# Warm-up matmuls on the tensor engine at the start of the second layer

A Trainium2 kernel in raw Bass, reviewed for correctness before it was run.

## The reference

~~~python
import math
import jax, jax.numpy as jnp
from jax import lax
import numpy as np
D_MODEL = 1024
BATCH = 1
SEQ = 128
DEPTH = 2
DEC_BATCH = 1
DEC_SEQ = 128
PAST_LEN = 128
GRID_W = 64
HEAD_DIM = 64
ROPE_THETA = 10000.0
ROPE_FREQS = HEAD_DIM // 4
Q_BLOCK = 128
RMS_EPS = 1e-6
N_EVEN = (DEPTH + 1) // 2
N_ODD = DEPTH // 2
A_Q_HEADS = 8
A_KV_HEADS = 2
A_GROUP = A_Q_HEADS // A_KV_HEADS
B_HEADS = 4
B_V_DIM = 2 * HEAD_DIM
A_Q_W = A_Q_HEADS * HEAD_DIM
A_KV_W = A_KV_HEADS * HEAD_DIM
B_QK_W = B_HEADS * 2 * HEAD_DIM
B_V_W = B_HEADS * B_V_DIM
AB_IN = A_Q_W + 2 * A_KV_W + 2 * B_QK_W + B_V_W
AB_OUT = A_Q_W + B_V_W
AB_SPLITS = (A_Q_W, A_Q_W + A_KV_W, A_Q_W + 2 * A_KV_W, A_Q_W + 2 * A_KV_W + B_QK_W,
             A_Q_W + 2 * A_KV_W + 2 * B_QK_W)
C_HEADS = 16
C_WIDTH = C_HEADS * HEAD_DIM
NA_ROWS = 8
NA_COLS = 16
N_EXPERTS = 16
N_GROUPS = 4
EXPERTS_PER_GROUP = N_EXPERTS // N_GROUPS
TOP_K = 2
D_EXPERT = 1024
kernel_name = 'hybrid_diffusion_prefix_step'
F32 = jnp.float32
def _rmsnorm(x, g):
    xf = x.astype(F32)
    y = xf * lax.rsqrt(jnp.mean(xf * xf, axis=-1, keepdims=True) + RMS_EPS)
    return (y * g.astype(F32)).astype(x.dtype)
def _modulation(cond, w, b):
    m = jax.nn.silu(cond) @ w + b
    return tuple(t[:, None, :] for t in jnp.split(m, 6, axis=-1))
def _adaln(x, g, shift, scale):
    return _rmsnorm(x, g) * (1.0 + scale) + shift
def _axial_rope(x):
    seq = x.shape[1]
    pos = jnp.arange(seq, dtype=jnp.int32)
    rows = (pos // GRID_W).astype(F32)
    cols = (pos % GRID_W).astype(F32)
    inv = ROPE_THETA ** (-jnp.arange(ROPE_FREQS, dtype=F32) / ROPE_FREQS)
    def rot(xa, p):
        ang = p[:, None] * inv[None, :]
        ang = jnp.concatenate([ang, ang], axis=-1)[None, :, None, :]
        x1, x2 = jnp.split(xa.astype(F32), 2, axis=-1)
        return xa.astype(F32) * jnp.cos(ang) + jnp.concatenate([-x2, x1], axis=-1) * jnp.sin(ang)
    half = HEAD_DIM // 2
    out = jnp.concatenate([rot(x[..., :half], rows), rot(x[..., half:], cols)], axis=-1)
    return out.astype(x.dtype)
def _blocks(x):
    b, s = x.shape[:2]
    return jnp.moveaxis(x.reshape(b, s // Q_BLOCK, Q_BLOCK, *x.shape[2:]), 1, 0)
def _unblocks(y):
    nb, b, qb = y.shape[:3]
    return jnp.moveaxis(y, 0, 1).reshape(b, nb * qb, *y.shape[3:])
def _gqa_attend(q, k, v):
    scale = HEAD_DIM ** -0.5
    def one(qb):
        s = jnp.einsum('bqhgd,bkhd->bhgqk', qb, k).astype(F32) * scale
        p = jax.nn.softmax(s, axis=-1).astype(v.dtype)
        return jnp.einsum('bhgqk,bkhd->bqhgd', p, v)
    return _unblocks(lax.map(one, _blocks(q)))
def _diff_attend(q1, q2, k1, k2, v, lam):
    scale = HEAD_DIM ** -0.5
    def one(qs):
        qb1, qb2 = qs
        p1 = jax.nn.softmax(jnp.einsum('bqhd,bkhd->bhqk', qb1, k1).astype(F32) * scale, axis=-1)
        p2 = jax.nn.softmax(jnp.einsum('bqhd,bkhd->bhqk', qb2, k2).astype(F32) * scale, axis=-1)
        a = (p1 - lam * p2).astype(v.dtype)
        return jnp.einsum('bhqk,bkhe->bqhe', a, v)
    return _unblocks(lax.map(one, (_blocks(q1), _blocks(q2))))
def _diff_lambda(lq1, lk1, lq2, lk2, lam_init):
    return (jnp.exp(jnp.sum(lq1.astype(F32) * lk1.astype(F32)))
            - jnp.exp(jnp.sum(lq2.astype(F32) * lk2.astype(F32))) + lam_init)
def _ab_project(h, w_in, aqn, akn, bqn, bkn, rope):
    b, s, _ = h.shape
    aq, ak, av, bq, bk, bv = jnp.split(h @ w_in, list(AB_SPLITS), axis=-1)
    aq = _rmsnorm(aq.reshape(b, s, A_Q_HEADS, HEAD_DIM), aqn)
    ak = _rmsnorm(ak.reshape(b, s, A_KV_HEADS, HEAD_DIM), akn)
    av = av.reshape(b, s, A_KV_HEADS, HEAD_DIM)
    bq = _rmsnorm(bq.reshape(b, s, 2 * B_HEADS, HEAD_DIM), bqn)
    bk = _rmsnorm(bk.reshape(b, s, 2 * B_HEADS, HEAD_DIM), bkn)
    bv = bv.reshape(b, s, B_HEADS, B_V_DIM)
    if rope:
        aq, ak, bq, bk = _axial_rope(aq), _axial_rope(ak), _axial_rope(bq), _axial_rope(bk)
    bq = bq.reshape(b, s, B_HEADS, 2, HEAD_DIM)
    bk = bk.reshape(b, s, B_HEADS, 2, HEAD_DIM)
    return aq, ak, av, bq, bk, bv
def _ab_mix(aq, ak, av, bq, bk, bv, lam, lam_init, subln, w_out):
    b, s = aq.shape[:2]
    oa = _gqa_attend(aq.reshape(b, s, A_KV_HEADS, A_GROUP, HEAD_DIM), ak, av).reshape(b, s, A_Q_W)
    ob = _diff_attend(bq[..., 0, :], bq[..., 1, :], bk[..., 0, :], bk[..., 1, :], bv, lam)
    ob = (_rmsnorm(ob, subln) * (1.0 - lam_init)).reshape(b, s, B_V_W)
    return jnp.concatenate([oa, ob], axis=-1) @ w_out
def _c_project(h, w_in, qn, kn):
    b, s, _ = h.shape
    q, k, v = jnp.split(h @ w_in, 3, axis=-1)
    q = _rmsnorm(q.reshape(b, s, C_HEADS, HEAD_DIM), qn)
    k = _rmsnorm(k.reshape(b, s, C_HEADS, HEAD_DIM), kn)
    return q, k, v.reshape(b, s, C_HEADS, HEAD_DIM)
def _na_attend(q, k, v, ctx_k, ctx_v, rpb):
    b, seq, h, d = q.shape
    rows = seq // GRID_W
    kh = min(NA_ROWS, rows)
    t = ctx_k.shape[1]
    qg = q.reshape(b, rows, GRID_W, h, d)
    r = jnp.arange(rows)
    row_start = jnp.clip(r - kh // 2, 0, rows - kh)
    row_idx = row_start[:, None] + jnp.arange(kh)[None, :]
    kw = k.reshape(b, rows, GRID_W, h, d)[:, row_idx].reshape(b, rows, kh * GRID_W, h, d)
    vw = v.reshape(b, rows, GRID_W, h, d)[:, row_idx].reshape(b, rows, kh * GRID_W, h, d)
    cols = jnp.arange(GRID_W)
    col_start = jnp.clip(cols - NA_COLS // 2, 0, GRID_W - NA_COLS)
    col_in = (cols[None, :] >= col_start[:, None]) & (cols[None, :] < col_start[:, None] + NA_COLS)
    mask = jnp.broadcast_to(col_in[:, None, :], (GRID_W, kh, GRID_W)).reshape(GRID_W, kh * GRID_W)
    row_off = row_idx - r[:, None]
    col_off = jnp.clip(cols[None, :] - cols[:, None], -(NA_COLS - 1), NA_COLS - 1)
    bias = rpb[:, row_off[:, :, None, None] + (NA_ROWS - 1), col_off[None, None, :, :] + (NA_COLS - 1)]
    bias = bias.transpose(1, 0, 3, 2, 4).reshape(rows, h, GRID_W, kh * GRID_W).astype(F32)
    scale = HEAD_DIM ** -0.5
    s_lat = jnp.einsum('brqhd,brkhd->brhqk', qg, kw).astype(F32) * scale + bias[None]
    s_lat = jnp.where(mask, s_lat, -jnp.inf)
    s_ctx = jnp.einsum('brqhd,bkhd->brhqk', qg, ctx_k).astype(F32) * scale
    p = jax.nn.softmax(jnp.concatenate([s_ctx, s_lat], axis=-1), axis=-1).astype(v.dtype)
    o = (jnp.einsum('brhqk,bkhd->brqhd', p[..., :t], ctx_v)
         + jnp.einsum('brhqk,brkhd->brqhd', p[..., t:], vw))
    return o.reshape(b, seq, h * d)
def _moe(h, w_router, b_router, w_gate, w_up, w_down):
    b, s, d = h.shape
    n = h.reshape(b * s, d)
    scores = jax.nn.softmax(n.astype(F32) @ w_router.astype(F32), axis=-1)
    sel = scores + b_router.astype(F32)
    grp = lax.top_k(sel.reshape(-1, N_GROUPS, EXPERTS_PER_GROUP), TOP_K)[0].sum(-1)
    best = jnp.argmax(grp, axis=-1)
    in_group = (jnp.arange(N_EXPERTS) // EXPERTS_PER_GROUP)[None, :] == best[:, None]
    _, idx = lax.top_k(jnp.where(in_group, sel, -jnp.inf), TOP_K)
    w = jnp.take_along_axis(scores, idx, axis=-1)
    w = w / jnp.sum(w, axis=-1, keepdims=True)
    gates = jnp.sum(jax.nn.one_hot(idx, N_EXPERTS, dtype=F32) * w[..., None], axis=1)
    hid = jax.nn.silu(jnp.einsum('nd,edf->enf', n, w_gate)) * jnp.einsum('nd,edf->enf', n, w_up)
    hid = hid * gates.T[:, :, None].astype(hid.dtype)
    return jnp.einsum('enf,efd->nd', hid, w_down).reshape(b, s, d)
def setup_inputs(seed: int = 0) -> dict:
    key = jax.random.key(seed)
    ks = iter(jax.random.split(key, 40))
    def nrm(shape, scale=1.0):
        return jax.random.normal(next(ks), shape, jnp.float32) * scale
    def gain(shape):
        return 1.0 + nrm(shape, 0.02)
    D = D_MODEL
    return {
        'x_prompt': nrm((BATCH, SEQ, D)),
        'x_sample': nrm((DEC_BATCH, DEC_SEQ, D)),
        'cache_a_k': nrm((DEC_BATCH, N_EVEN, PAST_LEN, A_KV_HEADS, HEAD_DIM)),
        'cache_a_v': nrm((DEC_BATCH, N_EVEN, PAST_LEN, A_KV_HEADS, HEAD_DIM)),
        'cache_b_k': nrm((DEC_BATCH, N_EVEN, PAST_LEN, B_HEADS, 2, HEAD_DIM)),
        'cache_b_v': nrm((DEC_BATCH, N_EVEN, PAST_LEN, B_HEADS, B_V_DIM)),
        'cache_c_k': nrm((DEC_BATCH, N_ODD, PAST_LEN, C_HEADS, HEAD_DIM)),
        'cache_c_v': nrm((DEC_BATCH, N_ODD, PAST_LEN, C_HEADS, HEAD_DIM)),
        'c': nrm((DEC_BATCH, D)),
        'c_ctx': nrm((D,)),
        'w_mod': nrm((DEPTH, D, 6 * D), 0.5 * D ** -0.5),
        'b_mod': nrm((DEPTH, 6 * D), 0.02),
        'norm_mix': gain((DEPTH, D)),
        'norm_ffn': gain((DEPTH, D)),
        'w_in_ab': nrm((N_EVEN, D, AB_IN), D ** -0.5),
        'w_out_ab': nrm((N_EVEN, AB_OUT, D), AB_OUT ** -0.5),
        'a_q_norm': gain((N_EVEN, HEAD_DIM)),
        'a_k_norm': gain((N_EVEN, HEAD_DIM)),
        'b_q_norm': gain((N_EVEN, HEAD_DIM)),
        'b_k_norm': gain((N_EVEN, HEAD_DIM)),
        'lam_q1': nrm((N_EVEN, HEAD_DIM), 0.1),
        'lam_k1': nrm((N_EVEN, HEAD_DIM), 0.1),
        'lam_q2': nrm((N_EVEN, HEAD_DIM), 0.1),
        'lam_k2': nrm((N_EVEN, HEAD_DIM), 0.1),
        'b_subln': gain((N_EVEN, B_V_DIM)),
        'w_in_c': nrm((N_ODD, D, 3 * C_WIDTH), D ** -0.5),
        'w_out_c': nrm((N_ODD, C_WIDTH, D), C_WIDTH ** -0.5),
        'c_q_norm': gain((N_ODD, HEAD_DIM)),
        'c_k_norm': gain((N_ODD, HEAD_DIM)),
        'c_rpb': nrm((N_ODD, C_HEADS, 2 * NA_ROWS - 1, 2 * NA_COLS - 1), 0.1),
        'w_router': nrm((D, N_EXPERTS), D ** -0.5),
        'b_router': nrm((N_EXPERTS,), 0.01),
        'w_gate': nrm((DEPTH, N_EXPERTS, D, D_EXPERT), D ** -0.5),
        'w_up': nrm((DEPTH, N_EXPERTS, D, D_EXPERT), D ** -0.5),
        'w_down': nrm((DEPTH, N_EXPERTS, D_EXPERT, D), D_EXPERT ** -0.5),
    }
def reference(x_prompt, x_sample, cache_a_k, cache_a_v, cache_b_k, cache_b_v, cache_c_k, cache_c_v,
              c, c_ctx, w_mod, b_mod, norm_mix, norm_ffn, w_in_ab, w_out_ab, a_q_norm, a_k_norm,
              b_q_norm, b_k_norm, lam_q1, lam_k1, lam_q2, lam_k2, b_subln, w_in_c, w_out_c,
              c_q_norm, c_k_norm, c_rpb, w_router, b_router, w_gate, w_up, w_down):
    xp, xs = x_prompt, x_sample
    cond_ctx = c_ctx[None, :]
    new_a_k, new_a_v, new_b_k, new_b_v, new_c_k, new_c_v = [], [], [], [], [], []
    for l in range(DEPTH):
        sh_p, sc_p, g_p, shf_p, scf_p, gf_p = _modulation(cond_ctx, w_mod[l], b_mod[l])
        sh_s, sc_s, g_s, shf_s, scf_s, gf_s = _modulation(c, w_mod[l], b_mod[l])
        hp = _adaln(xp, norm_mix[l], sh_p, sc_p)
        hs = _adaln(xs, norm_mix[l], sh_s, sc_s)
        if l % 2 == 0:
            e = l // 2
            lam_init = 0.8 - 0.6 * math.exp(-0.3 * l)
            lam = _diff_lambda(lam_q1[e], lam_k1[e], lam_q2[e], lam_k2[e], lam_init)
            aq, ak, av, bq, bk, bv = _ab_project(hp, w_in_ab[e], a_q_norm[e], a_k_norm[e],
                                                 b_q_norm[e], b_k_norm[e], False)
            new_a_k.append(ak)
            new_a_v.append(av)
            new_b_k.append(bk)
            new_b_v.append(bv)
            op = _ab_mix(aq, ak, av, bq, bk, bv, lam, lam_init, b_subln[e], w_out_ab[e])
            aq, ak, av, bq, bk, bv = _ab_project(hs, w_in_ab[e], a_q_norm[e], a_k_norm[e],
                                                 b_q_norm[e], b_k_norm[e], True)
            os_ = _ab_mix(aq,
                          jnp.concatenate([cache_a_k[:, e], ak], axis=1),
                          jnp.concatenate([cache_a_v[:, e], av], axis=1),
                          bq,
                          jnp.concatenate([cache_b_k[:, e], bk], axis=1),
                          jnp.concatenate([cache_b_v[:, e], bv], axis=1),
                          lam, lam_init, b_subln[e], w_out_ab[e])
        else:
            o = l // 2
            q, k, v = _c_project(hp, w_in_c[o], c_q_norm[o], c_k_norm[o])
            new_c_k.append(k)
            new_c_v.append(v)
            op = _gqa_attend(q[:, :, :, None, :], k, v).reshape(xp.shape[0], xp.shape[1], C_WIDTH) @ w_out_c[o]
            q, k, v = _c_project(hs, w_in_c[o], c_q_norm[o], c_k_norm[o])
            os_ = _na_attend(q, k, v, cache_c_k[:, o], cache_c_v[:, o], c_rpb[o]) @ w_out_c[o]
        xp = xp + g_p * op
        xs = xs + g_s * os_
        xp = xp + gf_p * _moe(_adaln(xp, norm_ffn[l], shf_p, scf_p), w_router, b_router,
                              w_gate[l], w_up[l], w_down[l])
        xs = xs + gf_s * _moe(_adaln(xs, norm_ffn[l], shf_s, scf_s), w_router, b_router,
                              w_gate[l], w_up[l], w_down[l])
    return (xp, xs,
            jnp.stack(new_a_k, axis=1), jnp.stack(new_a_v, axis=1),
            jnp.stack(new_b_k, axis=1), jnp.stack(new_b_v, axis=1),
            jnp.stack(new_c_k, axis=1), jnp.stack(new_c_v, axis=1))
_drawn_inputs = setup_inputs
def setup_inputs(seed=0):
    import zlib
    import numpy as np
    out = dict(_drawn_inputs(seed))
    spreads = {}
    factors = {'cache_a_k': 4.526,
     'norm_mix': 2.965,
     'a_q_norm': 8.0,
     'a_k_norm': 2.844,
     'b_q_norm': 3.96,
     'b_k_norm': 2.806,
     'lam_q2': 3.914,
     'lam_k2': 64.0,
     'b_subln': 8.0,
     'c_q_norm': 8.0,
     'c_k_norm': 2.692,
     'c_rpb': 4.538,
     'cache_b_k': 8.0,
     'cache_b_v': 8.0,
     'cache_c_v': 3.705,
     'lam_q1': 8.0,
     'lam_k1': 5.547}
    for name, (base, spread) in spreads.items():
        noise = np.random.default_rng([zlib.crc32(name.encode()), seed]).standard_normal(out[name].shape)
        drawn = base * np.exp(spread * noise) if base else spread * noise
        out[name] = __import__('jax').numpy.asarray(drawn.astype(out[name].dtype))
    for name, factor in factors.items():
        out[name] = (out[name] * factor).astype(out[name].dtype)
    return out
~~~

## The kernel before

This version passed the check below.

Parts that the change does not touch are left out, as marked.

~~~python
import numpy as np
import concourse.bass as bass
from concourse import mybir
from contextlib import ExitStack
F32 = mybir.dt.float32
I32 = mybir.dt.int32
ALU = mybir.AluOpType
ACT = mybir.ActivationFunctionType
AX = mybir.AxisListType
D = 1024
P = 128
DC = D // P
TT = 2
LAYERS = 2
HD = 64
GRID_W = 64
EPS = 1e-6
SCALE = HD ** -0.5
A_Q, A_KV, B_QK, B_V = 512, 128, 512, 512
AB_IN = A_Q + 2 * A_KV + 2 * B_QK + B_V
C_W = 1024
NE, NG, EG = 16, 4, 4
NA_COLS = 16
LAM_INIT = 0.2
MASKED = -1.0e30
UC = 512
SLOTS = 6
CAP = 64
ROUNDS_MAX = TT * P // CAP
PAIRS = NE // 2
MOE_UNITS = 12
GC = 4 * UC
AHEAD = 4
OUTSIDE = AHEAD + 2
CONST = {}
# ... lines 36 to 42 left out
NCONST = _at
NFIRST = CONST["upper"][0]
# ... lines 45 to 73 left out
NORMED = {0: [(0, 8, 0), (512, 2, 1), (768, 8, 2), (1280, 8, 3)], 1: [(0, 16, 4), (1024, 16, 5)]}
SPANS = {0: [(0, 640), (768, 1792)], 1: [(0, 2048)]}
SQUARED = {0: 1792, 1: 2048}
ROPED = [(0, 10), (768, 16)]
QKV_COLS = {0: AB_IN, 1: 3 * C_W}
IN_UNITS = {l: -(-QKV_COLS[l] // UC) for l in QKV_COLS}
Q_CHUNKS = {0: [0, 768], 1: [0, 512]}
O_COLS = {0: [0, 768], 1: [0, 512]}
K_JOBS = {(0, 0): 2, (0, 1): 3, (1, 0): 2, (1, 1): 4}
BATCHES = 4
TURNS = 2 * BATCHES
ORDER = {0: (2, 3, 0, 1), 1: (0, 1, 2, 3)}
def turn(l, j):
    return (1 if j < BATCHES else 0), ORDER[l][j % BATCHES]
FILL = {
# ... lines 89 to 153 left out
EMPTIED_BY = {"vecT": "dve", "bT": "dve", "modT": "dve", "T": "act", "S": "act", "PT": "act",
# ... lines 155 to 197 left out
def build(nc, a):
    ctx = ExitStack()
    with ctx:
        def sb(name, shape, dt=F32):
            return ctx.enter_context(nc.sbuf_tensor(name, shape, dt))
        def sem(name):
            return ctx.enter_context(nc.semaphore(name))
# ... lines 205 to 248 left out
        SLOT_COLS = ROUNDS_MAX * NE + 2
        slot_t = sb("slot_t", [P, TT, SLOT_COLS])
        gate_t = sb("gate_t", [P, TT, SLOT_COLS])
        bank = [ctx.enter_context(nc.psum_tensor(f"bank{i}", [P, 512], F32)) for i in range(8)]
        sums_bank = bank[0]
        def K(name):
            at, n = CONST[name]
# ... lines 256 to 261 left out
        QT = work[:, 8192:9216].rearrange("p (c q) -> p c q", c=8)
        KT = work[:, 9216:11264].rearrange("p (c k) -> p c k", c=8)
        PR = work[:, 11264:13312].rearrange("p (b h k) -> p b h k", b=2, h=4)
# ... lines 265 to 292 left out
        GT = work[:, 13824:14080].rearrange("p (t q) -> p t q", t=2)
# ... lines 294 to 314 left out
        gate_rows = nc.dram_tensor("gate_rows", (LAYERS, TT, D), F32, kind="Internal").ap()
        copies, bias_copied = nc.dram_tensor("bias_copies", (16, 3, 64, 32), F32, kind="Internal").ap(), sem("bias_copied")
# ... lines 317 to 327 left out
        M = [{n: sem(f"{n}{l}") for n in (
# ... lines 329 to 332 left out
        HALVED = [(0, 1, 0), (1, 0, 1), (1, 1, 0)]
# ... lines 334 to 397 left out
        def bank_of(name):
            return bank[1 + number[name] % 7]
        w_in = [a["w_in_ab"][0], a["w_in_c"][0]]
        w_out = [a["w_out_ab"][0], a["w_out_c"][0]]
# ... lines 402 to 626 left out
        def _(pe):
# ... lines 628 to 644 left out
            def mod(l, group, k):
# ... lines 646 to 649 left out
                for r in range(2):
                    if halves:
                        if r == 1:
                            norm(0, 0, 1)
                            keep_busy(3, bank[7])
                        pe.wait_ge(last_mod[r], 16)
                    for j in range(4):
# ... lines 657 to 665 left out
            def mod_transposed(l, group):
                pe.wait_ge(mod_emptied, 3 * l + group + 1)
                if (l, group) == (0, 0):
                    keep_busy(1)
                b = bank_free(("modT", l, group))
                for c in range(4):
                    ins = pe.transpose(b[:, c * P:(c + 1) * P], m4.rearrange("r (p c) -> r c p", c=4)[:, c, :], K("ident"))
                ins.then_inc(filled, 1)
            def norm(l, kind, t):
                pe.wait_ge(xn_ready, 4 * l + 2 * kind + 2 - t)
                for h in range(2):
                    transposes(("hT", l, kind, t, h), [channels(xn(kind, t), 4 * h + i) for i in range(4)])
            def keep_busy(times, where=sums_bank):
                for _ in range(times):
                    pe.matmul(where[:, 0:P], K("ident"), K("ident"), start=True, stop=True)
# ... lines 681 to 701 left out
            def heads_transposed(l, t):
# ... lines 703 to 705 left out
                X = qkv[t]
# ... lines 707 to 794 left out
                    ins = pe.matmul(b[:, 0:NE], modc[:, l, 2, 0, c:c + 1].to_broadcast([P, P]), wr[:, c, :], start=c == 0, stop=c == DC - 1)
                ins.then_inc(filled, 1)
            def rows_transposed(l):
                pe.wait_ge(x_ready, 8 * l + 4)
                for h in range(2):
                    transposes(("xT", l, h), [channels(x[:, 0, :], 4 * h + i) for i in range(4)])
            def positions(l):
                pe.wait_ge(ld_const, 16)
                if l == 1:
                    pe.wait_ge(mod_emptied, 6)
                    keep_busy(1)
                pe.wait_ge(mask_ready, l + 1)
                b = bank_free(("pos", l))
                pe.matmul(b[:, 0:16], K("upper"), chosen[:, 0, :], start=True, stop=True)
                pe.matmul(b[:, 16:32], K("upper"), chosen[:, 1, :], start=True, stop=False)
                pe.matmul(b[:, 16:32], K("ones"), chosen[:, 0, :], start=False, stop=True)
                pe.matmul(b[:, 32:48], K("ones"), chosen[:, 0, :], start=True, stop=False)
                pe.matmul(b[:, 32:48], K("ones"), chosen[:, 1, :], start=False, stop=True).then_inc(filled, 1)
            def meanwhile(l, point):
                job = {"in": project, "modT": mod_transposed, "wo": out_project, "rt": logits, "hk": token_rows,
                       "oT": outputs_transposed, "hT": norm, "T": heads_transposed, "pos": positions}
                for item in FILL[l].get(point, []):
                    if item[0] == "mod":
                        mod(*item[1:])
                    elif item[0] == "nextT":
                        mod_transposed(1, 0)
                    elif item[0] in ("rc", "xT"):
                        {"rc": shift_logits, "xT": rows_transposed}[item[0]](l)
                    else:
                        job[item[0]](l, *item[1:])
            def attention(l):
                meanwhile(l, "head")
                heads_transposed(l, 1)
                meanwhile(l, "keys")
                scores(l, 0)
                scores(l, 1)
                meanwhile(l, "scores")
                for j in range(TURNS):
                    probs_transposed(l, j)
                    if j + 2 < TURNS:
                        scores(l, j + 2)
                    meanwhile(l, (j,))
                    values(l, j)
                    meanwhile(l, j)
            def experts(l):
                m = M[l]
                def gather(n, first=False):
                    pe.wait_ge(m["picked"], n + 1)
                    for h in range(2):
                        if not first:
                            pe.wait_ge(m["gate_taken"], 2 * n + h - 1)
                        for c in range(4):
                            for t in range(TT):
                                at = (4 * h + c) * P
                                ins = pe.matmul(bank[h][:, c * P:(c + 1) * P], htok(t)[:, at:at + P], pick[:, t, :],
                                                start=t == 0, stop=t == 1)
                        ins.then_inc(m["gathered"], 1)
                def scatter(n):
                    for h in range(2):
                        pe.wait_ge(m[f"yd{h}_ready"], n)
                        for t in (1, 0):
                            pe.matmul(bank[4 + 2 * t + h][:, :], GT[:, t, :], yd[:, h * UC:(h + 1) * UC],
                                      start=True, stop=True).then_inc(m["scattered"], 1)
                def product(n, k, banks, lhs, ready, half_done=None):
                    early = isinstance(n, int)
                    turn_of = ring_turn(n, k) if early else k - OUTSIDE
                    kept = turn_of is None
                    apart = kept and (n, k) == (0, SLOTS + 2)
                    slots = [0, 0] if kept else [moe_slot(l, turn_of + e) for e in range(2)]
                    h = k // 2 % 2
                    for e in range(2):
                        if apart:
                            pe.wait_ge(m[f"kept_loaded{e}"], 128)
                        elif kept:
                            pe.wait_ge(ahead_ld[l][e], 16 * (n + 1))
                        else:
                            pe.wait_ge(moe_ld[l][slots[e]], (0 if early else 32 * n) + 16 * (1 + turn_of // SLOTS))
                    def weights(e, c, j):
                        if apart:
                            return kept_rows(e, c, j)
                        return (ahead[e] if kept else rows4[slots[e]])[:, c, j * UC:(j + 1) * UC]
                    pe.wait_ge(ready, 2 * n + 1 + h)
                    for j in range(2):
                        if (k, j) == (0, 1):
                            pe.wait_ge(ready, 2 * n + 2)
                        for c in range(4):
                            for e in range(2):
                                ins = pe.matmul(bank[banks[j]][64 * e:64 * e + 64, :], lhs[:, 4 * h + c, 64 * e:64 * e + 64],
                                                weights(e, c, j),
                                                start=(h, c) == (0, 0), stop=(h, c) == (1, 3), tile_position=(0, 64 * e))
                                if (j, c) == (1, 3) and not kept:
                                    ins.then_inc(moe_used[l], 1)
                        if early and (n, k, j) == (0, SLOTS, 1):
                            ins.then_inc(m["up_done"], 1)
                        if half_done and j == 0:
                            ins.then_inc(half_done, 1)
                def last_product(n):
                    k = MOE_UNITS - 2
                    slots = [moe_slot(l, k + e - OUTSIDE) for e in range(2)]
                    pe.wait_ge(m["ht_ready"], 2 * n + 2)
                    for half in range(2):
                        pe.wait_ge(last_ld[l][half], 32)
                        for j in range(2):
                            for c in range(2 * half, 2 * half + 2):
                                for e in range(2):
                                    ins = pe.matmul(bank[6 + j][64 * e:64 * e + 64, :], hidT[:, 4 + c, 64 * e:64 * e + 64],
                                                    rows4[slots[e]][:, c, j * UC:(j + 1) * UC],
                                                    start=False, stop=c == 3, tile_position=(0, 64 * e))
                                    if (j, c) == (1, 3):
                                        ins.then_inc(moe_used[l], 1)
                            if (half, j) == (1, 0):
                                ins.then_inc(m["down_half"], 1)
                def expert_gate_rows(t):
                    pe.wait_ge(gates_taken, 2 * l + 2)
                    for u in range(2):
                        i = 4 + 2 * u + t
                        pe.matmul(bank[4 + 2 * t + u][:, :], K("selg")[:, i:i + 1].to_broadcast([P, P]), gates[:, l, :],
                                  start=True, stop=True).then_inc(m["gates_spread"], 1)
                def last_scatter(n):
                    for t in (1, 0):
                        for h in range(2):
                            if t == 1:
                                pe.wait_ge(m[f"yd{h}_ready"], n)
                            pe.matmul(bank[4 + 2 * t + h][:, :], GT[:, t, :], yd[:, h * UC:(h + 1) * UC],
                                      start=True, stop=True).then_inc(m["scattered"], 1)
                def hidden_transposed(n, h):
                    pe.wait_ge(m["hid_done"], 2 * n + h + 1)
                    for c in range(4):
                        ins = pe.transpose(bank[4 + h][:, c * P:(c + 1) * P], quarter(hid, h, c), K("ident"))
                    ins.then_inc(m["ht_done"], 1)
                last = number["modT", 1, 0] if l == 0 else number["pos", 1]
                before, behind = ([jobs[k][0] for k in range(last - 6, last + 1) if (bank_of(jobs[k][0]) is bank[1]) == first] for first in (True, False))
                pe.wait_ge(*emptied_by(before[0]))
                for t in range(TT):
                    for h in range(2):
                        pe.wait_ge(*emptied_by(("hk", l, t, h)))
                pe.sem_inc(moe_used[l], SLOTS + OUTSIDE)
                def pair(n, final=False):
                    product(n, 0, (0, 1), hgT, m["hg_ready"])
                    if not (isinstance(n, int) and n == 0):
                        scatter(n)
                    pe.wait_ge(m["gates_picked"], n + 1)
                    for t in range(TT):
                        ins = pe.transpose(bank[3][:, t * P:(t + 1) * P], gpick[:, t, :], K("ident"))
                    ins.then_inc(m["gt_done"], 1)
                    product(n, 2, (0, 1), hgT, m["hg_ready"], m["gate_half"])
                    pe.wait_ge(m["gt_ready"], n + 1)
                    if final:
                        pe.wait_ge(m["y_added"], 4 * n + 4)
                        expert_gate_rows(1)
                    product(n, 4, (2, 3), hgT, m["hg_ready"])
                    if final:
                        expert_gate_rows(0)
                        pe.wait_ge(m["gates_ready"], 4)
                    product(n, 6, (2, 3), hgT, m["hg_ready"], m["up_half"])
                    if not (isinstance(n, int) and n == 0):
                        pe.wait_ge(m["y_added"], 4 * n + 4)
                    hidden_transposed(n, 0)
                    if not final:
                        gather(n + 1)
                    hidden_transposed(n, 1)
                    product(n, 8, (6, 7), hidT, m["ht_ready"])
                    if final:
                        last_product(n)
                    else:
                        product(n, 10, (6, 7), hidT, m["ht_ready"], m["down_half"])
                pe.sem_inc(m["scattered"], 4)
                if AHEAD > 2:
                    keep_busy(5)
                gather(0, first=True)
                for name in behind:
                    pe.wait_ge(*emptied_by(name))
                pair(0)
                pair(1)
                pe.wait_ge(rounds_ready, l + 1)
                more = pe.value_load(rounds[0:1, 0:1], min_val=0, max_val=ROUNDS_MAX - 1)
                with pe.Fori(2, more * PAIRS + (PAIRS - 1)) as n:
                    pair(n)
                pair(more * PAIRS + (PAIRS - 1), final=True)
                last_scatter(more * PAIRS + PAIRS)
                return more
            pe.wait_ge(ld_first, 16)
            pe.wait_ge(ld_vec, 80)
            for name, rows in ((("vecT",), vecs), (("bT",), bvec)):
                n, b = rows.shape[0], bank_free(name)
                for c in range(DC):
                    ins = pe.transpose(b[:, c * n:(c + 1) * n], channels(rows, c), K("ident")[0:n, 0:n])
                ins.then_inc(filled, 1)
            pe.wait_ge(cond_ready, 1)
            for k in range(4):
                mod(0, 0, k)
            for l in range(LAYERS):
                if l == 1:
                    for k in range(2):
                        mod(1, 1, k)
                    pe.wait_ge(M[0]["y_added"], more * (4 * PAIRS) + (4 * PAIRS + 4))
                else:
                    mod_transposed(0, 0)
                if l == 1:
                    norm(1, 0, 1)
                meanwhile(l, "front")
                attention(l)
                more = experts(l)
        @block.scalar
        def _(act):
            for row, src in ((0, a["c_ctx"]), (1, a["c"]), (2, a["norm_mix"]), (4, a["norm_ffn"])):
                n = 2 if row >= 2 else 1
                src = src.rearrange("(r p) -> r p", p=D) if len(src.shape) == 1 else src
                act.dma_start(vecs[row:row + n, :], src).then_inc(ld_vec, 16)
            act.dma_start(bvec, a["b_mod"].rearrange("l (r p) -> (l r) p", p=D)).then_inc(ld_vec, 16)
            act.dma_start(const[:, 0:NFIRST], a["tables"][:, 0:NFIRST]).then_inc(ld_first, 16)
            def mod(l, group):
                g = 3 * l + group
                act.wait_ge(mod_used, 4 * g + 4)
                if g:
                    act.wait_ge(filled, fill(("modT",) + divmod(g - 1, 3)))
                    act.wait_ge(gates_taken, 2 * l + max(group - 1, 0))
                act.activation(m4[:, :], sums_bank[:, :], ACT.Copy).then_inc(mod_emptied, 1)
            def norm(l, kind, t):
                done = 4 * (2 * l + kind)
                if halved(l, kind, t):
                    for u in range(2):
                        act.wait_ge(x_ready, done - 1 - 2 * t + u)
                        at = t + 4 * u
                        act.activation(xn(kind, t)[:, u * UC:(u + 1) * UC], x[:, t, u * UC:(u + 1) * UC], ACT.Square,
                                       accum_out=ss[:, at:at + 1]).then_inc(half_squares if u == 0 else ssq_ready, 1)
                    return
                act.wait_ge(*((ld_x[t], 16) if done == 0 else (x_ready, done - 2 * t)))
                act.activation(xn(kind, t), x[:, t, :], ACT.Square, accum_out=ss[:, t:t + 1]).then_inc(ssq_ready, 1)
            def modulate(l, kind, t):
                act.wait_ge(mod_ready, 2 * l + kind + 1)
                name = ("hT", l, kind, t, 0)
                act.wait_ge(filled, fill(name))
                for c in range(8 if (kind, t) == (1, 0) else 4):
                    if c == 4:
                        ins.then_inc(emptied["act"], 1)
                        name = ("hT", l, 1, 0, 1)
                        act.wait_ge(filled, fill(name))
                    ins = act.activation(hT[:, c, t * P:(t + 1) * P], bank_of(name)[:, c % 4 * P:(c % 4 + 1) * P], ACT.Identity,
                                         bias=modc[:, l, 2 * kind, t, c:c + 1], scale=modc[:, l, 2 * kind + 1, t, c:c + 1])
                ins.then_inc(emptied["act"], 1)
            def rows_transposed(l):
                name = ("xT", l, 0)
                act.wait_ge(filled, fill(name))
                act.activation(hT[:, 0:4, 0:P], bank_of(name)[:, :].rearrange("p (c q) -> p c q", c=4), ACT.Copy).then_inc(emptied["act"], 1)
            def router(l, t):
                act.wait_ge(logit_max, TT * l + 2 - t)
                ins = act.activation(sco[:, t, :], bank_of(("rt", l, 1))[:, 0:NE] if t else lg[:, :], ACT.Exp, bias=st2[:, t:t + 1],
                                     accum_out=st2[:, 2 + t:3 + t])
                ins.then_inc(emptied["act"] if t else prompt_scored, 1)
            def token_rows(l, t):
                act.wait_ge(out_kv[l], 64 if l == 0 else 32)
                for h in range(2):
                    name = ("hk", l, t, h)
                    act.wait_ge(filled, fill(name))
                    act.activation(htok(t)[:, h * UC:(h + 1) * UC], bank_of(name)[:, :], ACT.Copy).then_inc(emptied["act"], 1)
            def project(l, u, t):
                name, n, m = ("qkv", l, u, t), unit_cols(("in", l, u)), squared_cols(l, u)
                b = bank_of(name)
                act.wait_ge(filled, fill(name))
                ins = act.activation(qkv[t][:, u * UC:u * UC + n], b[:, 0:n], ACT.Copy)
                if m:
                    ins.then_inc(copied, 1)
                    act.wait_ge(copied, squares_of(name))
                    act.activation(b[:, 0:m], b[:, 0:m], ACT.Square).then_inc(squares, 1)
                else:
                    ins.then_inc(emptied["act"], 1)
            def heads_transposed(l, t):
                own = P * t
                for i in range(2 + K_JOBS[l, t]):
                    name = ("T", l, t, i)
                    act.wait_ge(filled, fill(name))
                    src = bank_of(name)[:, :].rearrange("p (c q) -> p c q", c=4)
                    if i < 2:
                        dst = QT[:, 4 * i:4 * i + 4, :]
                    elif l == 1:
                        at = 0 if i >= 4 else own
                        dst = KT[:, 4 * (i % 2):4 * (i % 2) + 4, at:at + P]
                    elif i == 2:
                        for kv in range(2):
                            for half in range(2):
                                ins = act.activation(KT[64 * half:64 * half + 64, kv, 0:own + P],
                                                     bank_of(name)[64 * kv:64 * kv + 64, 0:own + P], ACT.Copy)
                        ins.then_inc(emptied["act"], 1)
                        continue
                    else:
                        at = 0 if i == 4 else own
                        dst = KT[:, 2:6, at:at + P]
                    act.activation(dst, src, ACT.Copy).then_inc(emptied["act"], 1)
            def exps(l, j):
                t, b = turn(l, j)
                nk = P * (1 + t)
                act.wait_ge(max_ready, l * TURNS + j + 1)
                if j >= 2:
                    pt, pb = turn(l, j - 2)
                    act.wait_ge(filled, fill(("PT", l, pt, pb, pt_jobs(l, pt, pb) - 1)))
                for e in range(2):
                    for i in range(2):
                        h = 2 * e + i
                        ins = act.activation(PR[:, j % 2, h, 0:nk], bank_of(("S", l, t, b, e))[:, i * nk:(i + 1) * nk], ACT.Exp,
                                             bias=nm[:, j % 2, h:h + 1], scale=SCALE, accum_out=rs[:, j % 2, h:h + 1])
                    ins.then_inc(emptied["act"], 1)
            def probs_transposed(l, j):
                t, b = turn(l, j)
                heads = 2 if l == 0 and b >= 2 else 4
                per = heads * (1 + t) // pt_jobs(l, t, b)
                for k in range(pt_jobs(l, t, b)):
                    name = ("PT", l, t, b, k)
                    act.wait_ge(filled, fill(name))
                    act.activation(PTs[:, j % 2, k * per:(k + 1) * per, :],
                                   bank_of(name)[:, 0:per * P].rearrange("p (c q) -> p c q", c=per),
                                   ACT.Copy).then_inc(emptied["act"], 1)
            def outputs_transposed(l, t):
                act.wait_ge(filled, fill(("oT", 0, t)))
                act.activation(oT(0, t, 4, 4), bank_of(("oT", 0, t))[:, :], ACT.Copy).then_inc(emptied["act"], 1)
            def meanwhile(l, point):
                for item in FILL[l].get(point, []):
                    if item[0] == "in" and engine_of[("qkv", l) + item[1:]] == "act" or item[0] == "in" and squared_cols(l, item[1]):
                        project(l, *item[1:])
                    elif item[0] == "mod" and item[3] == 3:
                        mod(*item[1:3])
                    elif item[0] in ("oT", "hT", "T"):
                        {"oT": outputs_transposed, "hT": modulate, "T": heads_transposed}[item[0]](l, *item[1:])
            def attention(l):
                meanwhile(l, "head")
                heads_transposed(l, 1)
                meanwhile(l, "keys")
                exps(l, 0)
                exps(l, 1)
                meanwhile(l, "scores")
                for j in range(TURNS):
                    probs_transposed(l, j)
                    if j == 6:
                        norm(l, 1, 1)
                    if j + 2 < TURNS:
                        exps(l, j + 2)
                    meanwhile(l, (j,))
                    if j + 1 < TURNS:
                        meanwhile(l, j)
            def experts(l):
                m = M[l]
                def gathered(n):
                    for h in range(2):
                        act.wait_ge(m["gathered"], 2 * n + h + 1)
                        act.activation(hgT[:, 4 * h:4 * h + 4, :], bank[h][:, :].rearrange("p (c s) -> p c s", c=4),
                                       ACT.Copy).then_inc(m["hg_ready"], 1)
                def hidden_transposed(n, h):
                    act.wait_ge(m["ht_done"], 2 * n + h + 1)
                    act.activation(hidT[:, 4 * h:4 * h + 4, :], bank[4 + h][:, :].rearrange("p (c s) -> p c s", c=4),
                                   ACT.Copy).then_inc(m["ht_ready"], 1)
                def sigmoid(n, h):
                    if h == 0:
                        act.wait_ge(m["gate_half"], n + 1)
                    else:
                        act.wait_ge(moe_used[l], used(n, 3))
                    act.activation(sg[:, h * UC:(h + 1) * UC], bank[h][:, :], ACT.Sigmoid).then_inc(m["sig_done"], 1)
                def pair(n, final=False):
                    act.wait_ge(m["gt_done"], n + 1)
                    act.activation(GT[:, :, :], bank[3][:, 0:2 * P].rearrange("p (t q) -> p t q", t=2),
                                   ACT.Copy).then_inc(m["gt_ready"], 1)
                    sigmoid(n, 0)
                    sigmoid(n, 1)
                    if final:
                        for i, (t, u) in enumerate(((1, 0), (1, 1), (0, 0), (0, 1))):
                            act.wait_ge(m["gates_spread"], i + 1)
                            act.activation(gbuf[:, 2 * t + u, :], bank[4 + 2 * t + u][:, :], ACT.Copy).then_inc(m["gates_ready"], 1)
                    hidden_transposed(n, 0)
                    if not final:
                        gathered(n + 1)
                    hidden_transposed(n, 1)
                    act.wait_ge(moe_used[l], used(n, 11))
                    act.activation(yd[:, UC:2 * UC], bank[7][:, :], ACT.Copy).then_inc(m["yd1_ready"], 1)
                gathered(0)
                pair(0)
                pair(1)
                act.wait_ge(rounds_ready, l + 1)
                more = act.value_load(rounds[0:1, 0:1], min_val=0, max_val=ROUNDS_MAX - 1)
                with act.Fori(2, more * PAIRS + (PAIRS - 1)) as n:
                    pair(n)
                pair(more * PAIRS + (PAIRS - 1), final=True)
            act.wait_ge(*emptied_by(("vecT",)))
            act.activation(sig[:, :], vT[:, 0:16], ACT.Sigmoid).then_inc(sig_ready, 1)
            for l in range(LAYERS):
                norm(l, 0, 1)
                if l == 0:
                    mod(0, 0)
                else:
                    norm(l, 0, 0)
                modulate(l, 0, 1)
                if l == 0:
                    norm(0, 0, 0)
                meanwhile(l, "front")
                if l == 0:
                    act.wait_ge(lam_dot, 1)
                    act.activation(lam[:, 2:4], lam[:, 0:2], ACT.Exp).then_inc(lam_exp, 1)
                attention(l)
                modulate(l, 1, 1)
                router(l, 1)
                token_rows(l, 1)
                norm(l, 1, 0)
                rows_transposed(l)
# ... lines 1196 to 1202 left out
        def _(dve):
# ... lines 1204 to 1490 left out
            def experts(l):
# ... lines 1492 to 1510 left out
                def gated(n, h):
                    dve.wait_ge(m["sig_done"], 2 * n + h + 1)
                    half = slice(h * UC, (h + 1) * UC)
                    dve.tensor_tensor(hid[:, half], sg[:, half], bank[h][:, :], ALU.mult).then_inc(m["gate_taken"], 1)
                def hidden(n, h):
                    dve.wait_ge(m["gate_taken"], 2 * n + h + 1)
# ... lines 1517 to 1521 left out
                    else:
                        dve.wait_ge(moe_used[l], used(n, 7))
                    dve.tensor_tensor(hid[:, half], hid[:, half], bank[2 + h][:, :], ALU.mult).then_inc(m["hid_done"], 1)
                def add_scattered(n):
                    for h in range(2):
                        for t in (1, 0):
                            dve.wait_ge(m["scattered"], 4 * n + (2 * h + 2 - t))
                            cols = slice(h * UC, (h + 1) * UC)
                            dve.tensor_tensor(y[:, t, cols], y[:, t, cols], bank[4 + 2 * t + h][:, :], ALU.add).then_inc(m["y_added"], 1)
                def add_earlier(n):
                    dve.wait_ge(m["y_added"], 4 * n + 4)
# ... lines 1533 to 1539 left out
                def add_last(n, u, t):
                    count, cols = 2 * (1 - t) + u + 1, slice(u * UC, (u + 1) * UC)
                    dve.wait_ge(m["scattered"], 4 * n + count)
                    dve.tensor_tensor(tmp[:, u, :], bank[4 + 2 * t + u][:, :], gbuf[:, 2 * t + u, :], ALU.mult).then_inc(m["y_added"], 1)
                    dve.wait_ge(m["y_added"], 4 * n + count)
                    dve.tensor_tensor(x[:, t, cols], x[:, t, cols], tmp[:, u, :], ALU.add).then_inc(x_ready, 1)
                def pair(n, final=False):
# ... lines 1547 to 1557 left out
                    dve.wait_ge(m["down_half"], n + 1)
                    dve.tensor_copy(yd[:, 0:UC], bank[6][:, :]).then_inc(m["yd0_ready"], 1)
                    if isinstance(n, int) and n == 0:
                        then(dve.memset(work[:, 1024:3072], 0.0))
# ... lines 1562 to 1626 left out
_INS = ["x_prompt", "x_sample", "cache_a_k", "cache_a_v", "cache_b_k", "cache_b_v", "cache_c_k", "cache_c_v",
# ... lines 1628 to 1630 left out
_OUTS = [("y_prompt", (1, 128, 1024)), ("y_sample", (1, 128, 1024)),
# ... lines 1632 to 1634 left out
def kernel(**inputs):
# ... lines 1636 to 1639 left out
    for name in _INS:
        arr = np.ascontiguousarray(inputs[name])
        arrays["in_" + name] = arr
        aps[name] = nc.dram_tensor("in_" + name, arr.shape, mybir.dt.from_np(arr.dtype), kind="ExternalInput").ap()
    arrays["in_tables"] = constants()
    aps["tables"] = nc.dram_tensor("in_tables", (P, NCONST), F32, kind="ExternalInput").ap()
    for name, shape in _OUTS:
        flat = nc.dram_tensor("out_" + name, (P, int(np.prod(shape)) // P), F32, kind="ExternalOutput").ap()
# ... lines 1648 to 1652 left out
~~~

## The change

At the start of layer 1, the tensor engine transposes the normalised sample rows and then has nothing to do until ScalarE and VectorE have modulated them. The change fills that gap with four dummy identity matmuls, so that the array clock stays up for the projections that follow. They go to `bank[7]` instead of `sums_bank`, because bank 0 is holding the sums of `mod(1, 1)`. This mirrors the warm-up already issued after `norm(0, 0, 1)` in layer 0.

~~~diff
--- before.py
+++ after.py
@@ -991,8 +991,9 @@
                 else:
                     mod_transposed(0, 0)
                 if l == 1:
                     norm(1, 0, 1)
+                    keep_busy(4, bank[7])
                 meanwhile(l, "front")
                 attention(l)
                 more = experts(l)
         @block.scalar
~~~

## The check

The check is the build for the chip, then a run in the instruction-level simulator with its race detector on. The run must end, and the outputs must be finite and agree with the reference within bounds. The ways it can end:

A. it passes
B. a data race: two accesses to the same memory (SBUF, PSUM or DRAM) that nothing orders, a PSUM bank conflict among them
C. a semaphore race: a wait that different increments can meet, or an increment or clear that is not ordered with a wait and can change what the wait sees
D. deadlock or hang: instructions wait on each other for ever, whether the build finds the cycle, the simulator stops, or the run times out
E. NaN or inf turns up in an output or on the way
F. wrong values: finite, but they differ from the reference by more than the check allows
G. a read of memory that was never written or still holds another tile's data, or an access out of bounds
H. the build refuses the kernel: no space, an operand or instruction that the hardware rules do not allow, or a check of the builder such as low-precision accumulation
I. the chip stops the program with an error

## The review, before the run

The change adds only PE writes: four matmuls `pe.matmul(where[:, 0:P], K("ident"), K("ident"), start=True, stop=True)` into columns 0:128 of `bank[7]`. They carry no wait and no increment. The question is therefore who owns bank 7 at that moment.

**Earlier users of bank 7: safe.** In layer 0's experts, bank 7 holds the down product, which ACT copies to `yd`. `last_scatter` waits on `yd1_ready` before it overwrites the bank. It then holds the scatter for t=1, h=1, which DVE reads in `add_last`. PE waits for `y_added` at `more * (4 * PAIRS) + (4 * PAIRS + 4)`. With n = more·PAIRS + PAIRS this is 4n+4, so all four `add_last` reads are done.

**Bank 0: safe.** The `mod(1, 1)` sums stay untouched, because the dummies do not use the default `sums_bank`.

**Semaphores and hang: safe.** No count changes and no wait is added. `filled` still counts one per job.

**Operands: safe.** `ident` is resident, the shape is [128,128] fp32, and the output fits one bank.

**Later users of bank 7: safe.** A later ring job there is issued by the same PE queue after the dummies.

**The transposes issued just before: doubtful.** `norm(1, 0, 1)` fills two ring jobs, `("hT", 1, 0, 1, 0)` and `("hT", 1, 0, 1, 1)`. Their banks come from `bank[1 + number[name] % 7]`. `keep_busy` does not call `bank_free`, so nothing makes it avoid them. In layer 0 the same jobs are numbers 2 and 3, on banks 3 and 4, which is why bank 7 was harmless there. In layer 1 the numbers follow all of layer 0's jobs, ending with `("modT", 1, 0)`.

The job table is not shown, but most of the count can be rebuilt:
- `vecT` and `bT`: 2. `modT` (0,0), (0,1), (0,2), (1,0): 4.
- `qkv`: 5 units × 2 = 10.
- `T`: (2+2) + (2+3) = 9.
- `S`: 8 turns × 2 = 16.
- `PT`: four transposes per bank gives 2+2+1+1 for t=1 and 4 for t=0, so 10.
- Values: one job per turn, 8. `oT`: 2. `wo`: 4.
- `hT`: 8. `rt`: 2. `rc`: 1. `hk`: 4. `xT`: 2. `pos`: 1.

The sum is 83, so layer 0 uses numbers 0 to 82. `("hT", 1, 0, 1, 0)` is then number 83, and 83 % 7 = 6 selects `bank[7]`. The second half is number 84, on bank 1. The `PT` and values counts are inferred, so this is likely and not proved.

If it holds, PE fills bank 7 with four transposed chunks and increments `filled`. ACT's `modulate(1, 0, 1)` waits for that fill and reads `bank_of(name)[:, c % 4 * P:...]`. Meanwhile PE writes the identity over chunk 0, columns 0:128 of the same bank. The increment precedes the dummies, and PE does not wait for the ACT `emptied` increment. Nothing orders this write against that read.

The Trainium skill's PSUM page says that a TensorE write and a ScalarE read on one bank and quadrant at the same time collide, even at disjoint columns. The race detector should report this before outputs are compared. Without a detector, chunk 0 of the sample's layer 1 activations would become a modulated identity, which gives finite wrong values.

If the ring count differs so that neither `hT` job falls on bank 7, every suspicion above is closed and the change passes.

**Numerics and uninitialised reads:** the dummies produce nothing that is meant to be read, and no NaN source appears.

Least trusted: the hard-coded `bank[7]` directly after `norm(1, 0, 1)`, against the rotating `bank_of`.

A 0.30, B 0.61, C 0.01, D 0.01, E 0.01, F 0.04, G 0.01, H 0.005, I 0.005

Forecast: B.

## The result

The version failed with a data race.

~~~text
PsumBankConflict: PSUM bank conflict (core 0): Activation READ(bank7) and the earlier PE WRITE(bank7) both use PSUM bank 7, partitions 0-31, and nothing orders them: the earlier instruction is PE instruction #1537 and engine Activation is only synchronized with PE instructions through #1529. Two engines may not access one 2048-byte PSUM bank within the same 32-partition quadrant at the same time, reads included and whether or not their bytes overlap (here partitions 0-127 on PE and 0-127 on Activation): the bank is one single-ported RAM per partition and the hardware does not arbitrate. On trn2 the NEFF runs to completion and NRT reports TRAINIUM_NC_ERROR_TYPE_PSUM_COLLISION (NRT_EXEC_COMPLETED_WITH_ERR, code 1004), a colliding read can return corrupted data and a colliding Activation or DVE write is mostly dropped; measured for every pairing of a PE write, an Activation read or write and a DVE read or write in one block, clean across quadrants and across banks. Order the two with a semaphore wait, or put them on different banks. (neuron-cc's scheduler fences such pairs, in a pass concourse does not run; Tile serializes the accesses to each PSUM bank.)
Prior Instruction I-2512 :  PE Matmult out=[dt.float32@bank7_set:[[512, 128], [1, 128]]] in=[dt.float32@const_set:[[859, 128], [1, 128]], dt.float32@const_set:[[859, 128], [1, 128]]] start_tensor_calc=True stop_tensor_calc=True tile_size=(128, 128) tile_position=(0, 0) 
Current Instruction I-4180 : ACT Activation wait:S[bank_filled]>=84 out=[dt.float32@hT_set+128:[[2048, 128], [1, 128]]] in=[dt.float32@bank7_set:[[512, 128], [1, 128]], dt.float32@modc_set+72:[[128, 128], [1, 1]], dt.float32@modc_set+88:[[128, 128], [1, 1]], 0] func=ActivationFunctionType.Identity 
~~~

## The repair

A later version passed the same check. Against the failing version:

~~~diff
--- before.py
+++ after.py
@@ -986,19 +986,19 @@
             for l in range(LAYERS):
                 if l == 1:
                     for k in range(2):
                         mod(1, 1, k)
                     pe.wait_ge(M[0]["y_added"], more * (4 * PAIRS) + (4 * PAIRS + 4))
                 else:
                     mod_transposed(0, 0)
                 if l == 1:
                     norm(1, 0, 1)
-                    keep_busy(4, bank[7])
+                    keep_busy(4, bank[2])
                 meanwhile(l, "front")
                 attention(l)
                 more = experts(l)
         @block.scalar
         def _(act):
             for row, src in ((0, a["c_ctx"]), (1, a["c"]), (2, a["norm_mix"]), (4, a["norm_ffn"])):
                 n = 2 if row >= 2 else 1
                 src = src.rearrange("(r p) -> r p", p=D) if len(src.shape) == 1 else src
                 act.dma_start(vecs[row:row + n, :], src).then_inc(ld_vec, 16)
~~~

## Why

**The fault.** The one added line, `keep_busy(4, bank[7])`, writes a bank that still holds unread data. `keep_busy` issues only `pe.matmul(where[:, 0:P], K("ident"), K("ident"), start=True, stop=True)`. It takes no ring turn through `bank_free`, waits for nothing and increments nothing.

Just before it, `norm(1, 0, 1)` fills two ring jobs, `("hT", 1, 0, 1, 0)` and `("hT", 1, 0, 1, 1)`. Their banks come from `bank[1 + number[name] % 7]`. The tool's reader waits for `S[bank_filled]>=84`. Each job increments `filled` once, so that is job 83 counting from zero. 83 % 7 = 6 gives `bank[7]`. Job 84 goes to `bank[1]` and job 85 to `bank[2]`.

**The two instructions.** The prior one is a PE matmul with the same `const_set` range for both operands and bank 7 as output, 128 columns wide. That is one of the four dummies. The current one is an ACT `Identity` into `hT_set+128` with bias at `modc_set+72` and scale at `modc_set+88`. A `modc` row has 128 columns: two layers of 4·2·8 = 64. Offset 72 = 64 + 8 is layer 1, kind 0, t = 1, c = 0. So the reader is the first activation of `modulate(1, 0, 1)`.

**Order of events.**
1. PE fills bank 7 with four transposed chunks and raises `filled` to 84.
2. PE fills bank 1 for job 84.
3. PE writes the identity product four times into bank 7, columns 0:128.
4. ACT, having waited for step 1 but not for step 3, reads those columns.

ACT knows PE's progress through #1529, and the write is #1537. The gap of eight fits four transposes of job 84 plus four dummies, if waits are not counted. On that count #1537 is the last dummy. Nothing holds PE back until ACT has emptied the bank, and nothing tells ACT that the dummies have run.

**More than a bank conflict.** The dummies destroy data. If they run before ACT reads, ACT modulates an identity matrix in place of chunk 0 of the sample's normalised rows. The tool names the PE write as the earlier access, so the checked run had that order. No output values are shown.

**The repair.** Its only changed line is `keep_busy(4, bank[2])`. Neither unread `hT` job lies on bank 2.
- The last shown use of bank 2 before this point is the up product of the final pair in layer 0. DVE reads it in `hidden`, and PE has already waited on that in `hidden_transposed` through `pe.wait_ge(m["hid_done"], 2 * n + h + 1)`.
- The next ring job there, number 85, is written by PE itself after the dummies, and its reader waits for a later `filled` increment.

The repaired version passed. It cures the fault, because the dummies no longer overwrite live data. The repair changes nothing else.

The cure still relies on a literal bank. If the number of ring jobs changes modulo 7, bank 2 may become one of the live ones. A wait for job 83's emptied increment before the dummies would also order the accesses (not run), but PE would then sit idle in the gap that the dummies were to fill.

Going back to the default `sums_bank` is doubtful (not run). Two parts of `mod(1, 1)` have just been issued, and ACT copies bank 0 out only when `mod_used` shows all four.

**Not settled.** The job table is left out, so the full list behind number 83 is not shown; only its end value is confirmed. Whether the outputs would have exceeded the bounds was not run.

## On a chip

Yes, it can do harm, depending on the timing, which nothing in the code fixes. The Trainium skill's PSUM page says that a TensorE write and a ScalarE read at the same time on one bank and quadrant end the run with status 1004 and can return wrong data. By the code, even without an overlap in time, a dummy that lands before ACT's read replaces the first chunk of layer 1's normalised sample rows with an identity product.

## The review in hindsight

The review forecast the right letter and the right pair of accesses. The deciding step was to ask which banks the two jobs of `norm(1, 0, 1)` occupy, instead of trusting the `bank[7]` that works in layer 0. It rebuilt the ring count as 83 and took "83 % 7 = 6 selects `bank[7]`". The tool's `S[bank_filled]>=84` on bank 7 confirms both the job number and the bank.

It also saw the second half of the argument: "The increment precedes the dummies, and PE does not wait for the ACT `emptied` increment." That is the missing order the tool reports.

The count rested on inferred numbers for `PT` and for the values jobs, and the review said so. That uncertainty explains the 0.30 left on a pass.

## What to carry to other kernels

Dummy work that writes a real PSUM bank needs an owner check like any other write: find who last filled that bank and whether the reader is ordered before the dummy. When banks rotate by job number, a literal bank index that is free at one point of the program may be live at another, so work out the number modulo the ring at each place. Row tiles that share a bank and quadrant apart, program order on PE orders the dummies against PE's own other writes, not against an engine that still has to read what PE has just produced.
